# A change to a kernel

A Trainium2 kernel in Tile. Each change is traced through the code before it is run; then its result is given, and at the end why.

## The inputs

From the reference program:

~~~python
D_MODEL = 1024
BATCH = 1
SEQ = 256
DEPTH = 1
HEAD_DIM = 64
MIX_WIDTH = D_MODEL
RWKV_WIDTH = MIX_WIDTH // 2
MOBA_WIDTH = MIX_WIDTH - RWKV_WIDTH
RWKV_HEADS = RWKV_WIDTH // HEAD_DIM
MOBA_HEADS = MOBA_WIDTH // HEAD_DIM
DECAY_LORA = max(32, int(round(1.8 * D_MODEL ** 0.5 / 32)) * 32)
AAA_LORA = max(32, int(round(1.8 * D_MODEL ** 0.5 / 32)) * 32)
GATE_LORA = max(32, int(round(0.6 * D_MODEL ** 0.8 / 32)) * 32)
RWKV_LN_EPS = 64e-5
RWKV_PROJ = 3 * RWKV_WIDTH + DECAY_LORA + AAA_LORA + GATE_LORA
MOBA_PROJ = 3 * MOBA_WIDTH
IN_COLS = RWKV_PROJ + MOBA_PROJ
MOBA_BLOCK = 256
MOBA_TOPK = 3
MOBA_QUERY_CHUNK = 16
N_EXPERTS = 32
TOP_K = 4
D_FF = D_MODEL
SWIGLU_LIMIT = 7.0
SWIGLU_ALPHA = 1.702
EXPERT_ROWS = 128
NORM_EPS = 1e-6
kernel_name = 'hybrid_rwkv7_moba_moe_adaln_block'
~~~

The reference program's inputs, by name, type and shape:

~~~text
x: float32 [1, 256, 1024]
c: float32 [1, 1024]
w_ada: float32 [1, 1024, 6144]
b_ada: float32 [1, 6144]
norm1_g: float32 [1, 1024]
w_in: float32 [1, 1024, 3360]
rwkv_mu: float32 [1, 1824]
rwkv_w0: float32 [1, 512]
rwkv_w_up: float32 [1, 64, 512]
rwkv_a0: float32 [1, 512]
rwkv_a_up: float32 [1, 64, 512]
rwkv_g_up: float32 [1, 160, 512]
rwkv_k_k: float32 [1, 512]
rwkv_k_a: float32 [1, 512]
rwkv_r_k: float32 [1, 8, 64]
rwkv_ln_g: float32 [1, 512]
rwkv_ln_b: float32 [1, 512]
q_norm_g: float32 [1, 64]
k_norm_g: float32 [1, 64]
w_out: float32 [1, 1024, 1024]
norm2_g: float32 [1, 1024]
w_router: float32 [1, 1024, 32]
b_router: float32 [1, 32]
w_gate_up: float32 [1, 32, 1024, 2048]
b_gate_up: float32 [1, 32, 2048]
w_down: float32 [1, 32, 1024, 1024]
b_down: float32 [1, 32, 1024]
~~~

## The kernel

This version passes the check below. Parts that the changes do not touch are left out, as marked.

~~~python
import math
from contextlib import ExitStack
import numpy as np
import concourse.bass as bass
import concourse.tile as tile
from concourse import mybir
from concourse.bass import ds
import concourse._compat as _compat
def _warn_once_fixed(msg, *args, **kwargs):
    kwargs.pop("level", None)
_compat.warn_once_per_call_stack = _warn_once_fixed
_compat.log.warn_once_per_call_stack = _warn_once_fixed
bass.log.warn_once_per_call_stack = _warn_once_fixed
F32 = mybir.dt.float32
F32R = mybir.dt.float32r
I32 = mybir.dt.int32
AF = mybir.ActivationFunctionType
ALU = mybir.AluOpType
AX = mybir.AxisListType
PSUM = bass.MemoryType.PSUM
D = 1024
T = 256
KC = 8
NE = 32
SL = 64
DECAY = math.exp(-0.5)
NORM_EPS = 1e-6
LN_EPS = 64e-5
FIRST = 1000.0
_CST = {}
def _consts():
    cols = []
    def put(name, a):
        a = np.asarray(a, np.float32)
        _CST[name] = (sum(x.shape[1] for x in cols), a.shape[1])
        cols.append(a)
    p = np.arange(128)
    s = p % 64
    j = np.arange(64)
    put("ident", np.eye(128))
    put("tri", (p[:, None] < p[None, :]))
    put("pidx", p[:, None])
    put("slot", np.broadcast_to(FIRST + j[None, :], (128, 64)))
    put("ones", np.ones((128, 1)))
    strict = (s[:, None] < j[None, :]).astype(np.float32)
# ... lines 46 to 62 left out
_CONST = _consts()
NKEEP = 128 + 128 + 64 + 1 + 1
CST_COLS = _CONST.shape[1]
NU = 24
_ORDER = ("..la.........b.......lbldkc.ba.a.acac.aaaalbbbllb.aflb.llabb.bllbl.blgbab..laab.albbablb..blcellbba.alllabl..b"
          "lblblbblblal.llbalb.bb..c.cb.bbabbccbl.c.c.bbbbbbbbb.c.ll..lllllbggggglglglclg.gc.gcl.degd.g.gggcgcgggdcgcdlg."
          "dg.gcglg.dggllgeegd.cellgblggcdgg.dcgedccggcgic..cdccdgdgddgccdg.e..d.ccgh.gd.cdc.gccgdeihceihdidhddc.ejddhil."
          "dicdeddcdidhdd.ic.d.ihdddhi.cdhcicdddhdlihhllijcjdlddddldcddjdfcldjcljdjfddffjj..fddjfffdgdkjhf.djjjjdff..fcjd"
          "jfjfjk.jjdfjj.kkk.fkej.jjkkkk.jkkklkkk........j.d.")
_STREAM = (3, 8, 12, 19, 1, 5, 0, 4, 2, 7, 11, 6, 20, 9, 10, 17, 22, 21, 15, 14, 16, 13, 23, 18, 24, 25, 40, 30, 29, 35, 36, 31, 49, 28, 41, 42, 43, 34, 27, 44, 50, 32, 26, 64, 51, 52, 45, 65, 38, 47, 46, 57, 48, 33, 58, 66, 37, 54, 53, 55, 56, 61, 60, 68, 59, 39, 67, 70, 63, 69, 62, 71, 72)
class Threads:
    def __init__(self):
        self.events = set()
    def step(self, name, t):
        return next(t, StopIteration)
    def run(self, threads, order):
        pending = {}
        for name in order:
            w = pending.get(name)
            assert w is None or w[0] != "wait" or w[1] in self.events, (name, w)
            y = self.step(name, threads[name])
            if y is not None and y is not StopIteration and y[0] == "set":
                self.events.add(y[1])
                y = None
            pending[name] = y
        assert all(pending[n] is StopIteration for n in threads if n != "."), pending
_ROWS = {}
# ... lines 90 to 94 left out
NROW = _n
def body(ctx, tc, cst, x, c, w_ada, b_ada, norm1_g, w_in, rwkv_mu, rwkv_w0, rwkv_w_up, rwkv_a0, rwkv_a_up, rwkv_g_up,
         rwkv_k_k, rwkv_k_a, rwkv_r_k, rwkv_ln_g, rwkv_ln_b, q_norm_g, k_norm_g, w_out, norm2_g, w_router, b_router,
         w_gate_up, b_gate_up, w_down, b_down, out, dbg=None, stop=99):
    nc = tc.nc
    mm = nc.tensor.matmul
    tr = nc.tensor.transpose
    act = nc.scalar.activation
    V = nc.vector
    G = nc.gpsimd
    cp = ctx.enter_context(tc.tile_pool(name="cp", bufs=1))
    up = ctx.enter_context(tc.tile_pool(name="up", bufs=NU // 2))
    sm = ctx.enter_context(tc.tile_pool(name="sm", bufs=2))
    pp = ctx.enter_context(tc.tile_pool(name="pp", bufs=1, space=PSUM))
# ... lines 109 to 111 left out
    def find(wide, kind="f"):
        if not wide:
            for e in live:
                if e[1] == kind and None in e[2]:
                    return e
        if len(live) < NU // 2:
            return ()
        return None
    def U(name, wide=False, kind="f"):
        e = find(wide, kind)
        assert e is not None, (name, [x[1:] for x in live])
        if e == ():
            nsl[0] += 1
            e = [up.tile([128, 4096], F32, name=f"u{nsl[0]}_" + (name if isinstance(name, str) else "_".join(str(z) for z in name)), tag="u"), kind, [None, None]]
            live.append(e)
        if wide:
            e[2] = [name, name]
            return e[0]
        i = e[2].index(None)
        e[2][i] = name
        return e[0][:, i * 2048:(i + 1) * 2048]
    def release(name):
        for e in live:
            if name in e[2]:
                e[2] = [None if x == name else x for x in e[2]]
                if e[2] == [None, None]:
                    live.remove(e)
                return
        raise KeyError(name)
    def S2(name, dims=None):
        t = sm.tile([128, 512], F32, name=name, tag="s2", bufs=8)
        return t
    def PB(name):
        return pp.tile([128, 512], F32, name=name, tag="B", bufs=8)
    def split(t, o, src, n):
        hi = t[:, o:o + n]
        act(hi.bitcast(F32R), src, AF.Copy)
        V.tensor_tensor(out=t[:, o + n:o + 2 * n].bitcast(F32R), in0=src, in1=hi, op=ALU.subtract)
    def mm3(out, a, b, start, stop, **kw):
        for i, (p, q_) in enumerate(((0, 0), (0, 1), (1, 0))):
            mm(out, a[p].bitcast(F32R), b[q_].bitcast(F32R), start=start and i == 0, stop=stop and i == 2, **kw)
    def dump(name, t):
        if dbg is not None and name in dbg:
            nc.gpsimd.dma_start(out=dbg[name], in_=t)
    def dram(ap, offset, dims):
        return bass.AP(tensor=ap.tensor, offset=ap.offset + offset, ap=dims)
    X = U("x").rearrange("p (t d) -> p t d", t=2)
    CK = cp.tile([128, NKEEP], F32, name="cst_k")
    CH = U("cst")
    crow = cp.tile([8, 128], F32, name="crow")
    pack = cp.tile([128, 128], F32, name="pack")
    pack2 = cp.tile([12, 256], F32, name="pack2")
    p2 = cp.tile([128, 24], F32, name="p2")
    V.memset(pack, 0.0)
    wm = U("wm")
    lor = U("lor")
    wr = cp.tile([128, KC, NE], F32, name="wr")
    br = cp.tile([128, NE], F32, name="br")
    bgu = cp.tile([128, 512], F32, name="bgu")
    def cc(name, lo=0, n=None):
        o, w = _CST[name]
        b = o + lo
        e = o + (w if n is None else lo + n)
        return CK[:, b:e] if o < NKEEP else CH[:, b - NKEEP:e - NKEEP]
    ident = cc("ident")
    ones = cc("ones")
    plan = []
    def q(name, fills, slot=1):
        plan.append((name, fills, slot))
    nsm = [0]
    def small(dst, src):
        nsm[0] += 1
        q(("small", nsm[0]), lambda: nc.sync.dma_start(out=dst, in_=src), 0)
    def rows(ap, k0, nk, c0, n):
        return ap[0, k0 * 128:(k0 + nk) * 128, c0:c0 + n].rearrange("(k p) n -> p k n", p=128)
    def ld(src, nk, n):
        def f(t):
            nc.sync.dma_start(out=t[:, 0:nk * n].rearrange("p (k n) -> p k n", k=nk), in_=src)
        return f
    def ada0(part, j):
        def f(t):
            tv = t.rearrange("p (k a n) -> p k a n", k=4, a=2)
            for k in range(4):
                r = (4 * j + k) * 128
                nc.sync.dma_start(out=tv[:, k], in_=dram(w_ada, r * 6 * D + part * 256, [[6 * D, 128], [D, 2], [1, 256]]))
        return f
    def packed(name, ap):
        r0, n = _ROWS[name]
        size = min(int(np.prod(ap.shape)), 128 * n)
        full = size // 128
        small(pack[r0:r0 + full, :], dram(ap, 0, [[128, full], [1, 128]]))
        if size % 128:
            small(pack[r0 + full:r0 + full + 1, 0:size % 128], dram(ap, full * 128, [[128, 1], [1, size % 128]]))
    wu = wm[:, 0:512]
    wg = wm[:, 512:1536].rearrange("p (a n) -> p a n", a=2)
    wx = wm[:, 1536:1792].rearrange("p (k n) -> p k n", k=KC)
    NL = CST_COLS - NKEEP
    lng, lnb = (CH[:, NL + i * 256:NL + (i + 1) * 256].rearrange("p (b n) -> p b n", b=4) for i in range(2))
    WCOL = {"k": 512, "r": 0, "v": 1024}
    small(CK, cst[:, 0:NKEEP])
    small(crow, dram(c, 0, [[128, 8], [1, 128]]))
    for t in range(2):
        small(X[:, t, :], x[0, t * 128:(t + 1) * 128, :])
    def qada0(part):
        for j in range(2):
            q(("ada0", part, j), ada0(part, j))
    def qwin(name, half):
        q(("win", name, half), ld(rows(w_in, half * 4, 4, WCOL[name], 512), 4, 512))
# ... lines 220 to 232 left out
    def second():
        nc.sync.dma_start(out=pack2[0:8, :], in_=dram(b_ada, 3 * D, [[256, 8], [1, 256]]))
        nc.sync.dma_start(out=pack2[8:12, :], in_=dram(norm2_g, 0, [[256, 4], [1, 256]]))
    q(("second",), second, 0)
    for name, ap in (("q_norm_g", q_norm_g), ("k_norm_g", k_norm_g)):
        small(pack[_ROWS[name][0]:_ROWS[name][0] + 1, :].rearrange("p (a b) -> p a b", a=2),
              dram(ap, 0, [[64, 1], [0, 2], [1, 64]]))
    qada0(1)
    qada0(2)
    small(wu[0:64, :], rwkv_w_up[0])
    small(wu[64:128, :], rwkv_a_up[0])
    small(wx, w_in[0, :, 1792:1824].rearrange("(k p) n -> p k n", p=128))
    qwin("k", 1)
    qada0(3)
    small(wg[:, 0, :], rwkv_g_up[0, 0:128, :])
    small(wg[0:32, 1, :], rwkv_g_up[0, 128:160, :])
    small(CH[:, 0:cst.shape[1] - NKEEP], cst[:, NKEEP:])
    qwin("r", 1)
    qwin("v", 1)
    for t, ap in ((lng, rwkv_ln_g), (lnb, rwkv_ln_b)):
        for half in range(2):
            small(t[half * 64:(half + 1) * 64], dram(ap, (1 - half) * 64, [[0, 64], [128, 4], [1, 64]]))
    def qm(name):
        for h in range(2):
            q(("winm", name, h), ld(rows(w_in, h * 4, 4, 1824 + 512 * "qkv".index(name), 512), 4, 512))
    for g in (1, 2):
        for k in range(KC):
            q(("ada", g, k), ld(rows(w_ada, k, 1, g * 2048, 2048), 1, 2048))
            if (g, k) in ((1, 7), (2, 3)):
                qm("q" if g == 1 else "v")
                if g == 1:
                    qm("k")
    small(wr.rearrange("p (a r) n -> p a r n", r=2), w_router[0].rearrange("(a p r) n -> p a r n", p=128, r=2))
    small(br, dram(b_router, 0, [[0, 128], [1, NE]]))
    for i in range(4):
        small(bgu[32 * i:32 * i + 32, :], b_gate_up[0, :, i * 512:(i + 1) * 512])
    for i in range(2):
        q(("wo", "m", i), ld(rows(w_out, 4 + 2 * i, 2, 0, 1024), 2, 1024))
    def wor(i):
        def f(t):
            for half in range(2):
                for q_ in range(2):
                    nc.sync.dma_start(out=t[q_ * 64:(q_ + 1) * 64, half * 1024:(half + 1) * 1024],
                                      in_=dram(w_out, (4 * i + 1 - half + 2 * q_) * 64 * D, [[D, 64], [1, D]]))
        return f
    for i in range(2):
        q(("wo", "r", i), wor(i))
    def gu(e, k):
        return lambda t: nc.sync.dma_start(out=t, in_=w_gate_up[0, e, k * 256:(k + 1) * 256, :].rearrange("(p r) n -> p (r n)", r=2))
    def dn(e, i):
        return lambda t: nc.sync.dma_start(out=t, in_=w_down[0, e, i * 512:(i + 1) * 512, :].rearrange("(p r) n -> p (r n)", r=4))
    def qd(pair, i):
        for e in (2 * pair, 2 * pair + 1):
            q(("dn", e, i), dn(e, i), 2)
    DOWN = 2
# ... lines 288 to 294 left out
    LAST = ((0, 512), (512, 256), (768, 256))
    def dl(e, c0, w, i):
        def f(t):
            kk = 2048 // w
            tv = t.rearrange("p (k n) -> p k n", n=w)
            for h in range(kk // 4):
                r = (i * kk + h * 4) * 128
                nc.sync.dma_start(out=tv[:, h * 4:h * 4 + 4], in_=w_down[0, e, r:r + 512, c0:c0 + w].rearrange("(p r) n -> p r n", r=4))
        return f
    for c0, w in LAST:
        for i in range(w // 256):
            for e in (NE - 2, NE - 1):
                q(("dl", e, c0, i), dl(e, c0, w, i))
    plan[:len(_STREAM)] = [plan[i] for i in _STREAM]
    S = {"next": 0, "wmax": 0}
    mix = Threads()
    H = {"x", "cst", "wm", "lor"}
    W = {}
    held = [0]
    def load_next():
        name, f, slot = plan[S["next"]]
        if slot:
            t = U(name, slot == 2)
            f(t)
            W[name] = t
            held[0] += slot
        else:
            f()
        S["next"] += 1
    def fits():
        slot = plan[S["next"]][2]
        return not slot or find(slot == 2) is not None
    def pump():
        while S["wmax"] and S["next"] < len(plan) and fits() and held[0] + plan[S["next"]][2] <= S["wmax"]:
            load_next()
    def t_load():
        while True:
            if fits():
                load_next()
            yield
    def wmax(n):
        S["wmax"] = n
        pump()
    def done(name):
        W.pop(name)
        held[0] -= 2 if name[0] in ("gu", "dn") else 1
        release(name)
        pump()
    def need(name):
        while name not in W:
            assert fits(), ("no slot", name, H, list(W))
            load_next()
        return W[name]
    def take(name, kind="f", wide=False):
        assert name not in H
        H.add(name)
        return U(name, wide, kind)
    def drop(*names):
        for n in names:
            H.remove(n)
            release(n)
        pump()
# ... lines 357 to 361 left out
    par = cp.tile([128, 128], F32, name="par")
    def pr(name, i=0):
        return par[:, _ROWS[name][0] + i:_ROWS[name][0] + i + 1]
    def prs(name, lo=0, n=None):
        r0, k = _ROWS[name]
        return par[:, r0 + lo:r0 + lo + (k if n is None else n)]
    sc = cp.tile([128, KC], F32, name="sc")
    omu = cp.tile([128, 15], F32, name="omu")
    oka = cp.tile([128, 4], F32, name="oka")
    qg = cp.tile([128, 1], F32, name="qg")
    mhalf = cp.tile([128, 1], F32, name="mhalf")
    V.memset(mhalf, -0.5)
    lbias = cp.tile([128, 1], F32, name="lbias")
    V.memset(lbias, 8.0 * math.log(2.0))
    drk = cp.tile([128, 4, 2], F32, name="drk")
    def parameters(names):
        lo = _ROWS[names[0]][0]
        hi = sum(_ROWS[names[-1]])
        pk = PB("pk")
        tr(pk[:, 0:hi], pack[0:hi], ident[0:hi, 0:hi])
        V.tensor_copy(par[:, lo:hi], pk[:, lo:hi])
    def pairs(t, a, r):
        return t.rearrange("p (a q r) -> p a r q", a=4, r=2)[:, a, r, :]
    def rms(src, dst):
        ss = sm.tile([128, 2], F32, name="rss")
        act(dst, src, AF.Square, accum_out=ss[:, 0:1])
        V.tensor_scalar(ss[:, 0:1], ss[:, 0:1], 1.0 / D, NORM_EPS, op0=ALU.mult, op1=ALU.add)
        G.tensor_tensor(out=ss[:, 1:2], in0=ss[:, 0:1], in1=mhalf, op=ALU.pow)
        V.tensor_scalar(dst, src, ss[:, 1:2], None, op0=ALU.mult)
    def columns(ps, o, a, lo, n):
        for i in range(n):
            mm(ps[:, o + i:o + i + 1], a[:, lo + i * 128:lo + (i + 1) * 128], ones, start=True, stop=True)
    hs = [slice(0, 64), slice(64, 128)]
    ch2 = lambda t: t.rearrange("p b (c n) -> p b c n", c=4)
    q4 = lambda t: t.rearrange("p (a b t) -> p a b t", a=2, b=4)
    E_ = {}
    hT = take("hT").rearrange("p (k t) -> p k t", k=KC)
    xn = take("xn").rearrange("p (t d) -> p t d", t=2)
    m1 = cp.tile([128, 16], F32, name="m1")
    A1 = cp.tile([128, KC], F32, name="A1")
    nsh = [0]
    def evac(dst, ps, mcol, rows=128):
        sh = shifts[nsh[0] % 4]
        nsh[0] += 1
        act(sh[0:rows, 1:257], ps[0:rows], AF.Copy, scale=pr("rwkv_mu", mcol)[0:rows])
        V.scalar_tensor_tensor(dst, ps[0:rows], omu[0:rows, mcol:mcol + 1], sh[0:rows, 0:256], op0=ALU.mult, op1=ALU.add)
# ... lines 408 to 446 left out
    def hparts(k, tok=slice(0, 256)):
        h = E_["hs"][k // 4][:, k // 2 % 2 * 1024:k // 2 % 2 * 1024 + 1024].rearrange("p (a k t) -> p a k t", a=2, k=2)
        return [h[:, a, k % 2, tok] for a in range(2)]
# ... lines 450 to 477 left out
        V.tensor_tensor(out=sc, in0=sc, in1=pk[:, 0:8], op=ALU.mult)
# ... lines 479 to 500 left out
        def bank(name, c_):
            return pss[name][c_ // 2][:, (c_ % 2) * 256:(c_ % 2 + 1) * 256]
        def chunk(name, part, c_):
            w = E_["w", name, part // 2 if name == "lo" else part].rearrange("p (a k n) -> p a k n", a=2, k=4 if name == "lo" else 2)
            for k in (2 * part, 2 * part + 1):
                kw = k % (4 if name == "lo" else 2)
                mm3(bank(name, c_), [w[:, a, kw, c_ * 128:(c_ + 1) * 128] for a in range(2)], hparts(k),
                    start=(k == 0 and c_ % 2 == 0), stop=(k == KC - 1), skip_group_check=True)
# ... lines 509 to 547 left out
    def t_rwkv():
# ... lines 549 to 564 left out
        BK = take("bk").rearrange("p (b c a n) -> p b c a n", a=2, b=4, c=4)
        KRG = [take(f"krg{h}").rearrange("p (b c n) -> p b c n", b=4, c=4) for h in range(2)]
# ... lines 567 to 611 left out
        dec = cp.tile([128, 4, 4], F32, name="dec")
# ... lines 613 to 621 left out
        G.tensor_tensor(out=rkp, in0=r, in1=kp, op=ALU.mult)
# ... lines 623 to 626 left out
        XZ = take("xz").rearrange("p (a n) -> p a n", a=2)
# ... lines 628 to 632 left out
        GB = take("gb").rearrange("p (b c n) -> p b c n", b=4, c=4)
# ... lines 634 to 652 left out
        SB = take("sb").rearrange("p (b c h n) -> p b c h n", b=4, c=4, h=2)
# ... lines 654 to 662 left out
        def half(a, l):
            if len(a.shape) == 3:
                return a.rearrange("p b (i two m) -> p b i two m", two=2, m=2 ** l)[:, :, :, 0, :]
            return a.rearrange("p q c (i two m) -> p q (c i) two m", two=2, m=2 ** l)[:, :, :, 0, :]
        def flip(hh):
            h = hs[hh]
            ps = PB("pyt")
            for q_ in range(8):
                tr(ps[:, q_ * 64:(q_ + 1) * 64], Xi[h, q_, hh].rearrange("p c n -> p (c n)"), ident[h, h])
            act(Yi[:, :, :, hh, :].rearrange("p b g n -> p (b g) n"), ps.rearrange("p (q n) -> p q n", q=8), AF.Copy)
        def sb_part(i):
            ps = PB("psb")
            for c_ in range(4):
                tr(ps[:, c_ * 128:(c_ + 1) * 128], BK[:, i, c_, :, :].rearrange("p a n -> p (a n)"), ident)
            act(SB[:, i].rearrange("p c h n -> p (c h n)"), ps, AF.Copy)
# ... lines 678 to 711 left out
        TT = r.rearrange("p b t -> p (b t)").rearrange("p (b c n) -> p b c n", b=4, c=4)
# ... lines 713 to 722 left out
        E_.update(GB=GB, KRG=KRG, SB=SB, TT=TT, dec=dec, yT=XZ[:, 1, :].rearrange("p (b h t) -> p b h t", b=2, h=2))
        yield "wait", "val"
        yield from chain()
    def t_values():
        yield "wait", "proj"
        YG = take("yg").rearrange("p (a n) -> p a n", a=2)
# ... lines 729 to 763 left out
        E_.update(RS1=RS1, RS2=RS2, bv=bv)
        bon = cp.tile([128, 4, 4], F32, name="bon")
        ps = PB("pbon")
# ... lines 767 to 777 left out
        G.tensor_tensor(out=bv, in0=bv, in1=lnb[:, None, :, :].to_broadcast([128, 4, 4, 64]), op=ALU.add)
        yield
        yield "set", "val"
    def finish(c_, y):
        gT, bv = E_["gT"], E_["bv"]
        st = sm.tile([128, 3, 4], F32, name="gst")
        ysq = S2("ysq")[:, 0:256].rearrange("p (b n) -> p b n", b=4)
        V.tensor_reduce(out=st[:, 0, :], in_=y, axis=AX.X, op=ALU.add)
        V.scalar_tensor_tensor(y, st[:, 0, :, None].to_broadcast([128, 4, 64]), -1.0 / 64, y, op0=ALU.mult, op1=ALU.add)
        act(ysq, y, AF.Square)
        V.tensor_reduce(out=st[:, 1, :], in_=ysq, axis=AX.X, op=ALU.add)
        V.tensor_scalar(st[:, 1, :], st[:, 1, :], 1.0 / 64, LN_EPS, op0=ALU.mult, op1=ALU.add)
        G.tensor_tensor(out=st[:, 2, :], in0=st[:, 1, :], in1=mhalf.to_broadcast([128, 4]), op=ALU.pow)
        V.tensor_tensor(out=y, in0=y, in1=st[:, 2, :, None].to_broadcast([128, 4, 64]), op=ALU.mult)
        V.tensor_tensor(out=y, in0=y, in1=lng, op=ALU.mult)
        V.tensor_tensor(out=y, in0=y, in1=bv[:, c_], op=ALU.add)
        yield
        ps = PB("pyo")
# ... lines 796 to 798 left out
        V.tensor_tensor(out=E_["yT"][:, :, :, tok], in0=ps[:, 0:256].rearrange("p (b h t) -> p b h t", b=2, h=2), in1=gT[:, :, :, tok], op=ALU.mult)
        yield
        yield "set", f"y{c_}"
    def t_finish():
        for c_ in range(4):
            yield "wait", f"c{c_}"
            yield from finish(c_, E_[f"y{c_}"])
            if c_ == 3:
                drop("kr", "yg")
                dump("yT", E_["yT"])
    def chain():
        GB, KRG, SB, TT, dec = (E_[n] for n in ("GB", "KRG", "SB", "TT", "dec"))
        RS1, RS2 = E_["RS1"], E_["RS2"]
        yield
        for c_ in range(4):
# ... lines 814 to 853 left out
    def t_moba():
        yield "wait", "proj"
        yield "slots", 1
        QK = take("qk").rearrange("p (a t n) -> p a t n", a=2, t=2)
        mst = cp.tile([128, 2, 2, 8], F32, name="mst")
        for i, name in enumerate("qkv"):
# ... lines 860 to 870 left out
            for t in range(2):
                if i == 2:
                    if t == 0:
                        MV = take("mv").rearrange("p (a n) -> p a n", a=2)
# ... lines 875 to 888 left out
        QKT = take("qkt").rearrange("p (a b t) -> p a b t", a=2, b=4)
# ... lines 890 to 901 left out
        PBS = take("pbs")
# ... lines 903 to 905 left out
    def t_att(first):
# ... lines 907 to 911 left out
        for p in range(first, 4, 2):
# ... lines 913 to 932 left out
            PT = [S2("PT0"), S2("PT1")]
# ... lines 934 to 946 left out
            for hh in range(2):
                hd = 2 * p + hh
                mm(po[hs[hh], 128:256], vt[:, 1, hd * 64:(hd + 1) * 64], PT[hh][:, 256:384], start=False, stop=True, skip_group_check=True)
            V.tensor_copy(ym[:, p, :], po[:, 0:256])
            yield
        yield "set", f"ym{first}"
    s2 = cp.tile([128, KC], F32, name="s2")
    A2 = cp.tile([128, KC], F32, name="A2")
    g2z = cp.tile([128, D], F32, name="g2z")
    def t_mods():
        GA = None
        for g in (1, 2):
# ... lines 959 to 962 left out
            yield
            nc.sync.dma_start(out=a[0:1, gate], in_=dram(b_ada, (2 if g == 1 else 5) * D, [[D, 1], [1, D]]))
            yield
            for k in range(KC):
# ... lines 967 to 977 left out
            yield
            ps = PB("pcol")
            o = 1024 if g == 1 else 0
            for k in range(KC):
                mm(ps[:, k:k + 1], pairs(a[:, o:o + 1024], k // 2, k % 2), ones, start=True, stop=True)
            if g == 1:
                V.tensor_tensor(out=s2, in0=ps[:, 0:8], in1=p2[:, 0:8], op=ALU.add)
                GA = a.rearrange("p (a n) -> p a n", a=2)
                E_["g1"] = GA[:, 0]
            else:
                V.scalar_tensor_tensor(A2, ps[:, 0:8], 1.0, p2[:, 8:16], op0=ALU.add, op1=ALU.add)
                V.scalar_tensor_tensor(A2, A2, math.sqrt(D), p2[:, 16:24], op0=ALU.mult, op1=ALU.mult)
                tw = S2("tw")[:, 0:KC * NE].rearrange("p (k e) -> p k e", k=KC)
                sw = S2("sw")[:, 0:NE]
                V.tensor_tensor(out=tw, in0=wr, in1=s2[:, :, None].to_broadcast([128, KC, NE]), op=ALU.mult)
                V.tensor_reduce(out=sw, in_=tw.rearrange("p k e -> p e k"), axis=AX.X, op=ALU.add)
                V.tensor_tensor(out=wr, in0=wr, in1=A2[:, :, None].to_broadcast([128, KC, NE]), op=ALU.mult)
                yield
                ps = PB("psw")
                mm(ps[:, 0:NE], ones.to_broadcast([128, 128]), sw, start=True, stop=True)
                V.tensor_tensor(out=br, in0=ps[:, 0:NE], in1=br, op=ALU.add)
            yield
            for n in range(2):
                o = n * 512 if g == 1 else 1024 + n * 512
                ps = PB("pg1")
                mm(ps, ones.to_broadcast([128, 128]), a[:, o:o + 512], start=True, stop=True)
                act(GA[:, 0, n * 512:(n + 1) * 512] if g == 1 else g2z[:, n * 512:(n + 1) * 512], ps, AF.Copy)
                yield
            if g == 2:
                drop("acc2")
            yield "set", f"mod{g}"
    def t_out():
# ... lines 1010 to 1014 left out
        ps = [[PB(f"pwo{n}") for n in range(2)] for t in range(2)]
        def part(t, n, lhs, w, i, start, stop):
            mm(ps[t][n], lhs, w[:, i % 2, n * 512:(n + 1) * 512], start=start, stop=stop)
        for i in range(4):
            yield "wait", f"wo{i}"
            w = need(("wo", "m", i // 2)).rearrange("p (k n) -> p k n", k=2)
            for t in range(2):
                for n in range(2):
                    mm(ps[t][n], ym[:, i, t * 128:(t + 1) * 128], w[:, i % 2, n * 512:(n + 1) * 512], start=(i == 0), stop=False)
                if t == 0:
                    yield
# ... lines 1026 to 1029 left out
        def evac(t, n):
            o = S2("xo")
            xs = X[:, t, n * 512:(n + 1) * 512]
            V.tensor_tensor(out=o, in0=ps[t][n], in1=E_["g1"][:, n * 512:(n + 1) * 512], op=ALU.mult)
            V.tensor_tensor(out=xs, in0=xs, in1=o, op=ALU.add)
            act(o, xs, AF.Square, accum_out=rs_[:, t, 13 + n:14 + n])
        for t in range(2):
            for e in (2 * t, 2 * t + 1):
                yield "wait", f"y{e}"
            for a, b in [(i, n) for i in range(4) for n in range(2)] if t == 0 else [(i, n) for n in range(2) for i in range(4)]:
                if t == 0 and b == 0 or t == 1 and a % 2 == 0:
                    yield "unit", ("wo", "r", a // 2)
                w = need(("wo", "r", a // 2)).rearrange("p (k n) -> p k n", k=2)
                part(t, b, E_["yT"][:, a // 2, a % 2, t * 128:(t + 1) * 128], w, a, False, a == 3)
                if t == 1 and b == 1 and a % 2:
                    done(("wo", "r", a // 2))
                if a == 3:
                    evac(t, b)
                    yield "set", f"x{t}{b}"
        drop("xz", "acc1", "cst")
    rt = cp.tile([128, 2, 6, NE], F32, name="rt")
    lg, msk, tmp, wt_, rk = (rt[:, :, i, :] for i in range(5))
    rs_ = cp.tile([128, 2, 16], F32, name="rs_")
    flg = cp.tile([128, 1], I32, name="flg")
    def t_rank():
        first = prep(0)
        E_["prep"] = first
        E_["steps"] = gate_up(sel(0), lambda k: XG[0][0][:, k, 0:SL], lambda k: unit(0, k), True)
        yield "wait", "mod2"
        for t in range(2):
            plg = PB("plg")
            rn = rs_[:, t, 15:16]
            for n in range(2):
                yield "wait", f"x{t}{n}"
                ps = PB("pxt2")
                for i in range(4):
                    tr(ps[:, i * 128:(i + 1) * 128], pairs(X[:, t, :], 2 * n + i // 2, i % 2), ident)
                h = S2("h2")
                if n:
                    act(h, ps, AF.Copy)
                    V.tensor_scalar(rn, rs_[:, t, 13:14], rs_[:, t, 14:15], D * NORM_EPS, op0=ALU.add, op1=ALU.add)
                    G.tensor_tensor(out=rn, in0=rn, in1=mhalf, op=ALU.pow)
                    if t:
                        act(E_["xn2"][:, 1, :], X[:, 1, :], AF.Identity, scale=rn)
                else:
                    V.tensor_copy(h, ps)
                yield
                for i in range(4):
                    mm(plg[:, 0:NE], h[:, i * 128:(i + 1) * 128], wr[:, n * 4 + i, :], start=(n == 0 and i == 0), stop=(n == 1 and i == 3))
                if n == 0:
                    yield
            if t:
                next(E_["steps"])
            V.scalar_tensor_tensor(lg[:, t, :], plg[:, 0:NE], rn, br, op0=ALU.mult, op1=ALU.add)
            v8 = rs_[:, t, 0:8]
            V.max(out=v8, in_=lg[:, t, :])
            V.scalar_tensor_tensor(msk[:, t, :], lg[:, t, :], v8[:, 3:4], ones.to_broadcast([128, NE]), op0=ALU.is_gt, op1=ALU.mult, accum_out=rs_[:, t, 8:9])
            V.tensor_scalar(tmp[:, t, :], lg[:, t, :], v8[:, 3:4], None, op0=ALU.is_equal)
            V.tensor_tensor_scan(wt_[:, t, :], ones.to_broadcast([128, NE]), tmp[:, t, :], 0.0, op0=ALU.mult, op1=ALU.add)
            V.tensor_scalar(rs_[:, t, 9:10], rs_[:, t, 8:9], -1.0, 4.5, op0=ALU.mult, op1=ALU.add)
            V.scalar_tensor_tensor(tmp[:, t, :], wt_[:, t, :], rs_[:, t, 9:10], tmp[:, t, :], op0=ALU.is_lt, op1=ALU.mult)
            V.tensor_tensor(out=msk[:, t, :], in0=msk[:, t, :], in1=tmp[:, t, :], op=ALU.add)
            yield
            ps = PB("prk")
            if t:
                mm(ps[:, 0:NE], ones.to_broadcast([128, 128]), msk[:, 0, :], start=True, stop=False)
            mm(ps[:, 0:NE], cc("tri"), msk[:, t, :], start=(t == 0), stop=True)
            V.scalar_tensor_tensor(rk[:, t, :], ps[:, 0:NE], FIRST, msk[:, t, :], op0=ALU.add, op1=ALU.mult)
            if t == 0:
                yield "slots", 1
                E_["xn2"] = take("xn2").rearrange("p (t d) -> p t d", t=2)
                act(E_["xn2"][:, 0, :], X[:, 0, :], AF.Identity, scale=rn)
            next(first)
            yield
    def weights():
        for t in range(2):
            v8 = rs_[:, t, 0:8]
            V.tensor_scalar(rs_[:, t, 10:11], v8[:, 0:1], -1.0, None, op0=ALU.mult)
            act(wt_[:, t, :], lg[:, t, :], AF.Exp, bias=rs_[:, t, 10:11])
            V.scalar_tensor_tensor(wt_[:, t, :], wt_[:, t, :], 1.0, msk[:, t, :], op0=ALU.mult, op1=ALU.mult, accum_out=rs_[:, t, 11:12])
            V.reciprocal(rs_[:, t, 12:13], rs_[:, t, 11:12])
            V.tensor_scalar(wt_[:, t, :], wt_[:, t, :], rs_[:, t, 12:13], None, op0=ALU.mult)
        dump("lg", lg)
        dump("wt", wt_)
        dump("rk", rk)
    def counts():
        ps = PB("pcn")
        for t in range(2):
            mm(ps[:, 0:NE], ones.to_broadcast([128, 128]), msk[:, t, :], start=(t == 0), stop=(t == 1))
        V.tensor_reduce(out=rs_[:, 0, 13:14], in_=ps[:, 0:NE], axis=AX.X, op=ALU.max)
        V.tensor_scalar(rs_[:, 0, 14:15], rs_[:, 0, 13:14], SL + 0.5, None, op0=ALU.is_gt)
        V.tensor_copy(flg, rs_[:, 0, 14:15])
    def bias_load():
        bd = take("bd")[0:32, 0:1024]
        E_["bd"] = bd
        nc.sync.dma_start(out=bd, in_=b_down[0])
    def biases():
        bd = E_["bd"]
        V.tensor_tensor(out=bd, in0=bd, in1=g2z[0:32, :], op=ALU.mult)
        for t in range(2):
            ps = PB("pwt")
            tr(ps[0:NE, 0:128], wt_[:, t, :], ident)
            wT = S2("wT")[0:NE, 0:128]
            V.tensor_copy(wT, ps[0:NE, 0:128])
            yield
# ... lines 1135 to 1140 left out
        drop("bd")
    def gather(ranks, into, S2=S2, PB=PB):
        n = len(ranks) * SL
        oh = S2("oh").rearrange("p (t n) -> p t n", t=2)
        for t in range(2):
            for i, rank in enumerate(ranks):
                V.tensor_scalar(oh[:, t, i * SL:(i + 1) * SL], cc("slot"), rank[t], None, op0=ALU.is_equal)
            yield
        xg_ = into()
        xn2 = E_["xn2"]
        for k in range(KC):
# ... lines 1152 to 1154 left out
            if k % 2:
                act(xg_[:, k, 0:n], ps[:, 0:n], AF.Identity, scale=A2[:, k:k + 1], bias=s2[:, k:k + 1])
            else:
                V.tensor_scalar(xg_[:, k, 0:n], ps[:, 0:n], A2[:, k:k + 1], s2[:, k:k + 1], op0=ALU.mult, op1=ALU.add)
            yield
    def spread(ranks, weights, ct, S2=S2, PB=PB):
        n = len(ranks) * SL
        ow = S2("ow")
        for t in range(2):
            for b in range(len(ranks)):
                V.tensor_scalar(ow[:, t * 128 + b * SL:t * 128 + (b + 1) * SL], cc("slot"), ranks[b][t], weights[b][t], op0=ALU.is_equal, op1=ALU.mult)
        yield
        ps = PB("pct")
        for t in range(2):
            tr(ps[0:n, t * 128:(t + 1) * 128], ow[:, t * 128:t * 128 + n], ident)
        V.tensor_copy(ct[0:n], ps[0:n, 0:256])
        yield
    def gate_up(sel, xl, wk, apart=False, S2=S2, PA=lambda name: [PB(name + "0"), PB(name + "1")]):
        ps = PA("pgu")
        for a in range(2):
            for h in range(2):
                mm(ps[a][hs[h], :], sel(2 * a + h), bgu, start=True, stop=False, skip_group_check=True)
        if apart:
            yield None
        for k in range(KC):
            w = wk(k)
            for a in range(2):
                for h in range(2):
                    mm(ps[a][hs[h], :], xl(k), w[:, a * 1024 + h * 512:a * 1024 + (h + 1) * 512], start=False, stop=(k == KC - 1), skip_group_check=True)
            if k < KC - 1:
                yield None
        gt = S2("gt")
        ut = S2("ut")
        V.tensor_scalar(gt, ps[0], 7.0, None, op0=ALU.min)
        act(gt, gt, AF.Silu, scale=1.702)
        V.tensor_scalar(ut, ps[1], 7.0, -7.0, op0=ALU.min, op1=ALU.max)
        V.scalar_tensor_tensor(ut, ut, 1.0, gt, op0=ALU.add, op1=ALU.mult)
        yield ut
    def turn(ut, S2=S2, PB=PB):
        pt = PB("pat")
        for f in range(4):
            tr(pt[:, f * 128:(f + 1) * 128], ut.rearrange("p (q r) -> p r q", r=4)[:, f], ident)
        at = S2("at")
        act(at, pt, AF.Copy, scale=1.0 / 1.702)
        return at.rearrange("p (f h s) -> p f h s", f=4, h=2)
    def down(ats, wk, pz):
        for j in range(KC):
            w = [wk(b, j) for b in range(len(ats))]
            for n in range(2):
                for b, at in enumerate(ats):
                    mm(pz[n][hs[b], :], at[:, j % 4, j // 4, :], w[b][:, n * 512:(n + 1) * 512], start=(j == 0), stop=(j == KC - 1), skip_group_check=True)
            yield
    def scaled(pz, n, z):
        for i in range(2):
            V.tensor_tensor(out=z[i][0:n], in0=pz[i][0:n], in1=g2z[0:n, i * 512:(i + 1) * 512], op=ALU.mult)
    def combine(t, ct, z, n, ps):
        for i in range(2):
            mm(ps[i], ct[0:n, t * 128:(t + 1) * 128], z[i][0:n], start=True, stop=True)
        for i in range(2):
            xs = X[:, t, i * 512:(i + 1) * 512]
            V.tensor_tensor(out=xs, in0=ps[i], in1=xs, op=ALU.add)
    def overflow():
        xg_ = take("ovx").rearrange("p (k n) -> p k n", k=KC)
        wt2 = [take("ovw0"), take("ovw1")]
        scr = take("ovs")
        ov = scr[:, 1536:1584]
        ct = scr[:, 1792:2048]
        zz = [scr[:, 512:1024], scr[:, 1024:1536]]
        at_ = {"oh": (1024, 256), "ow": (1280, 256), "gt": (0, 512), "at": (0, 512), "ut": (512, 512)}
        def o2(name):
            return scr[:, at_[name][0]:sum(at_[name])]
        pa, pb = [PB("ova0"), PB("ova1")], PB("ovb")
        env = {"S2": o2, "PB": lambda name: pb}
        halves = pa
        bs = scr[:, 1600:1604]
        junk = scr[:, 1664:1728]
        flag = nc.values_load(flg[0:1, 0:1], min_val=0, max_val=1)
        with tc.If(flag > 0):
            cnt = ov[:, 0:1]
            V.memset(cnt, FIRST)
            with tc.For_i(0, NE, 1) as e:
                rank = [ov[:, 1 + t:2 + t] for t in range(2)]
                weight = [ov[:, 3 + t:4 + t] for t in range(2)]
                eq = ov[:, 8:40]
                V.tensor_scalar(eq, cc("slot")[:, 0:NE], cnt, None, op0=ALU.is_equal)
                for t in range(2):
                    V.scalar_tensor_tensor(junk[:, 0:NE], rk[:, t, :], 1.0, eq, op0=ALU.mult, op1=ALU.mult, accum_out=rank[t])
                    V.scalar_tensor_tensor(junk[:, NE:2 * NE], wt_[:, t, :], 1.0, eq, op0=ALU.mult, op1=ALU.mult, accum_out=weight[t])
                for i in range(4):
                    V.tensor_scalar(ov[:, 40:41], cnt, 32.0 * i - FIRST, None, op0=ALU.add)
                    V.tensor_scalar(bs[:, i:i + 1], cc("pidx"), ov[:, 40:41], None, op0=ALU.is_equal)
                for off in range(SL, T, SL):
                    for t in range(2):
                        V.tensor_scalar(rank[t], rank[t], -float(SL), None, op0=ALU.add)
                    for _ in gather([rank], lambda: xg_, **env):
                        pass
                    for _ in spread([rank], [weight], ct, **env):
                        pass
                    def wk(k):
                        w = wt2[k % 2]
                        nc.sync.dma_start(out=w, in_=w_gate_up[0, ds(e, 1), k // 2 * 256:k // 2 * 256 + 256, :].rearrange("a (p r) n -> r (a p) n", r=2)[k % 2])
                        return w
                    def wd(b, j):
                        w = wt2[(j // 2) % 2].rearrange("p (k n) -> p k n", k=2)
                        if j % 2 == 0:
                            nc.sync.dma_start(out=w, in_=w_down[0, ds(e, 1), j // 4 * 512:j // 4 * 512 + 512, :].rearrange("a (p q k) n -> q p (a k) n", p=128, k=2)[j // 2 % 2])
                        return w[:, j % 2]
                    for ut in gate_up(lambda i: bs[:, i:i + 1].to_broadcast([128, SL]), lambda k: xg_[:, k, 0:SL], wk, S2=o2, PA=lambda name: pa):
                        pass
                    for _ in down([turn(ut, **env)], wd, halves):
                        pass
                    scaled(halves, SL, zz)
                    for t in range(2):
                        combine(t, ct, zz, SL, halves)
                V.tensor_scalar(cnt, cnt, 1.0, None, op0=ALU.add)
        drop("ovx", "ovw0", "ovw1", "ovs")
    groups = [[0, 1]] + [list(range(i, min(i + 4, NE))) for i in range(2, NE, 4)]
    XG = {}
    def ranks(e):
        return [rk[:, t, e:e + 1] for t in range(2)]
    def prep(g):
        def into():
            t = take(f"xg{g}").rearrange("p (k n) -> p k n", k=KC)
            for i, e in enumerate(groups[g]):
                XG[e] = (t, i, g)
            return t
        yield from gather([ranks(e) for e in groups[g]], into)
    def unit(e, k):
        return need(("gu", e, k // 2))[:, k % 2 * 2048:k % 2 * 2048 + 2048]
    def sel(e):
        return lambda c_: ident[:, c_ * 32 + e:c_ * 32 + e + 1].to_broadcast([128, SL])
    class Pair:
        def __init__(self, pair):
            self.es = (2 * pair, 2 * pair + 1)
            self.at = [None, None]
        def turn(self, b, ut):
            self.at[b] = turn(ut)
        def start(self):
            self.pz = [PB("pz0"), PB("pz1")]
            self.steps = down(self.at, lambda b, j: need(("dn", self.es[b], j // 4)).rearrange("p (k n) -> p k n", k=4)[:, j % 4], self.pz)
        def down(self, j):
            next(self.steps)
            if j % 4 == 3:
                for e in self.es:
                    done(("dn", e, j // 4))
        def spread(self):
            self.ct = sm.tile([128, 256], F32, name="ct", bufs=2)
            return spread([ranks(e) for e in self.es], [[wt_[:, t, e:e + 1] for t in range(2)] for e in self.es], self.ct)
        def scaled(self):
            self.z = [S2("z0"), S2("z1")]
            scaled(self.pz, 128, self.z)
        def combine(self, t):
            combine(t, self.ct, self.z, 128, [PB("pcb0"), PB("pcb1")])
# ... lines 1308 to 1394 left out
        V.tensor_tensor(out=z[:, 0:w], in0=pz[:, 0:w], in1=g2z[:, c0:c0 + w], op=ALU.mult)
# ... lines 1396 to 1401 left out
_NAMES = ['x', 'c', 'w_ada', 'b_ada', 'norm1_g', 'w_in', 'rwkv_mu', 'rwkv_w0', 'rwkv_w_up', 'rwkv_a0', 'rwkv_a_up',
          'rwkv_g_up', 'rwkv_k_k', 'rwkv_k_a', 'rwkv_r_k', 'rwkv_ln_g', 'rwkv_ln_b', 'q_norm_g', 'k_norm_g', 'w_out',
          'norm2_g', 'w_router', 'b_router', 'w_gate_up', 'b_gate_up', 'w_down', 'b_down']
def kernel(**inputs):
# ... lines 1406 to 1411 left out
    args = {k[3:]: nc.dram_tensor(k, a.shape, mybir.dt.from_np(a.dtype), kind="ExternalInput").ap() for k, a in arrays.items()}
    out = nc.dram_tensor("out_0", (1, T, D), F32, kind="ExternalOutput").ap()
# ... lines 1414 to 1418 left out
~~~

## The check

Each version is built for the chip and then run in the instruction-level simulator with its race detector on. The run must end, and the outputs must be finite and agree with the reference within bounds. A version can fail by a data race, a semaphore race, a deadlock, NaN or inf, wrong values, a read of memory that it has not written, or a refusal by the build. The simulator fills memory that was never written with NaN and refuses most reads of bytes that still belong to an earlier tile. Tile gives a tile its slot at its first write; tiles of one tag take their slots in the order in which the code first writes them, while other ready work may be reordered; a deadlock over slots is found when the kernel is built.

## Change 1, to the kernel above

~~~diff
--- before.py
+++ after.py
@@ -69,7 +69,7 @@
           "dg.gcglg.dggllgeegd.cellgblggcdgg.dcgedccggcgic..cdccdgdgddgccdg.e..d.ccgh.gd.cdc.gccgdeihceihdidhddc.ejddhil."
           "dicdeddcdidhdd.ic.d.ihdddhi.cdhcicdddhdlihhllijcjdlddddldcddjdfcldjcljdjfddffjj..fddjfffdgdkjhf.djjjjdff..fcjd"
           "jfjfjk.jjdfjj.kkk.fkej.jjkkkk.jkkklkkk........j.d.")
-_STREAM = (3, 8, 12, 19, 1, 5, 0, 4, 2, 7, 11, 6, 20, 9, 10, 17, 22, 21, 15, 14, 16, 13, 23, 18, 24, 25, 40, 30, 29, 35, 36, 31, 49, 28, 41, 42, 43, 34, 27, 44, 50, 32, 26, 64, 51, 52, 45, 65, 38, 47, 46, 57, 48, 33, 58, 66, 37, 54, 53, 55, 56, 61, 60, 68, 59, 39, 67, 70, 63, 69, 62, 71, 72)
+_STREAM = (3, 8, 12, 19, 1, 5, 0, 4, 2, 7, 11, 6, 20, 9, 10, 17, 22, 21, 15, 14, 16, 13, 23, 18, 24, 25, 40, 30, 29, 35, 36, 31, 49, 28, 41, 42, 43, 34, 27, 44, 50, 32, 26, 64, 51, 52, 45, 38, 47, 46, 57, 48, 33, 58, 37, 54, 53, 55, 56, 61, 60, 59, 39, 66, 63, 65, 62, 67, 68)
 class Threads:
     def __init__(self):
         self.events = set()
@@ -158,16 +158,15 @@
     X = U("x").rearrange("p (t d) -> p t d", t=2)
     CK = cp.tile([128, NKEEP], F32, name="cst_k")
     CH = U("cst")
-    crow = cp.tile([8, 128], F32, name="crow")
-    pack = cp.tile([128, 128], F32, name="pack")
-    pack2 = cp.tile([12, 256], F32, name="pack2")
+    packs = cp.tile([128, 1024], F32, name="packs", tag="bgu")
+    pack, pack2, crow = packs[:, 0:128], packs[0:12, 128:384], packs[0:8, 384:512]
     p2 = cp.tile([128, 24], F32, name="p2")
     V.memset(pack, 0.0)
     wm = U("wm")
     lor = U("lor")
     wr = cp.tile([128, KC, NE], F32, name="wr")
     br = cp.tile([128, NE], F32, name="br")
-    bgu = cp.tile([128, 512], F32, name="bgu")
+    pick = cp.tile([128, 64], F32, name="pick")
     def cc(name, lo=0, n=None):
         o, w = _CST[name]
         b = o + lo
@@ -264,8 +263,6 @@
                     qm("k")
     small(wr.rearrange("p (a r) n -> p a r n", r=2), w_router[0].rearrange("(a p r) n -> p a r n", p=128, r=2))
     small(br, dram(b_router, 0, [[0, 128], [1, NE]]))
-    for i in range(4):
-        small(bgu[32 * i:32 * i + 32, :], b_gate_up[0, :, i * 512:(i + 1) * 512])
     for i in range(2):
         q(("wo", "m", i), ld(rows(w_out, 4 + 2 * i, 2, 0, 1024), 2, 1024))
     def wor(i):
@@ -984,6 +981,10 @@
                 V.tensor_tensor(out=s2, in0=ps[:, 0:8], in1=p2[:, 0:8], op=ALU.add)
                 GA = a.rearrange("p (a n) -> p a n", a=2)
                 E_["g1"] = GA[:, 0]
+                for d in range(2):
+                    for i in range(2):
+                        nc.sync.dma_start(out=GA[64 * d + 32 * i:64 * d + 32 * i + 32, 1].rearrange("p (j n) -> p j n", j=2),
+                                          in_=dram(b_gate_up, i * 512, [[2 * D, 32], [D, 2], [1, 512]]))
             else:
                 V.scalar_tensor_tensor(A2, ps[:, 0:8], 1.0, p2[:, 8:16], op0=ALU.add, op1=ALU.add)
                 V.scalar_tensor_tensor(A2, A2, math.sqrt(D), p2[:, 16:24], op0=ALU.mult, op1=ALU.mult)
@@ -992,6 +993,11 @@
                 V.tensor_tensor(out=tw, in0=wr, in1=s2[:, :, None].to_broadcast([128, KC, NE]), op=ALU.mult)
                 V.tensor_reduce(out=sw, in_=tw.rearrange("p k e -> p e k"), axis=AX.X, op=ALU.add)
                 V.tensor_tensor(out=wr, in0=wr, in1=A2[:, :, None].to_broadcast([128, KC, NE]), op=ALU.mult)
+                bg = cp.tile([128, 1024], F32, name="bgu", tag="bgu")
+                E_["bgu"] = bg.rearrange("p (j n) -> p j n", j=2)
+                act(bg.bitcast(F32R), GA[:, 1], AF.Copy)
+                V.tensor_tensor(out=bg[64:128].bitcast(F32R), in0=GA[64:128, 1], in1=bg[64:128], op=ALU.subtract)
+                V.tensor_tensor(out=pick, in0=ident[:, 0:64], in1=ident[:, 64:128], op=ALU.add)
                 yield
                 ps = PB("psw")
                 mm(ps[:, 0:NE], ones.to_broadcast([128, 128]), sw, start=True, stop=True)
@@ -1047,7 +1053,7 @@
                     evac(t, b)
                     yield "set", f"x{t}{b}"
         drop("xz", "acc1", "cst")
-    rt = cp.tile([128, 2, 6, NE], F32, name="rt")
+    rt = cp.tile([128, 2, 5, NE], F32, name="rt")
     lg, msk, tmp, wt_, rk = (rt[:, :, i, :] for i in range(5))
     rs_ = cp.tile([128, 2, 16], F32, name="rs_")
     flg = cp.tile([128, 1], I32, name="flg")
@@ -1169,11 +1175,14 @@
             tr(ps[0:n, t * 128:(t + 1) * 128], ow[:, t * 128:t * 128 + n], ident)
         V.tensor_copy(ct[0:n], ps[0:n, 0:256])
         yield
+    def both(o, t):
+        G.tensor_copy(o.bitcast(F32R).rearrange("p (h n) -> p h n", h=2), t[:, :, None].to_broadcast([128, 2, SL]))
+        return o.bitcast(F32R)
     def gate_up(sel, xl, wk, apart=False, S2=S2, PA=lambda name: [PB(name + "0"), PB(name + "1")]):
         ps = PA("pgu")
+        s_ = sel()
         for a in range(2):
-            for h in range(2):
-                mm(ps[a][hs[h], :], sel(2 * a + h), bgu, start=True, stop=False, skip_group_check=True)
+            mm(ps[a], s_, E_["bgu"][:, a, :].bitcast(F32R), start=True, stop=False, skip_group_check=True)
         if apart:
             yield None
         for k in range(KC):
@@ -1226,7 +1235,8 @@
         pa, pb = [PB("ova0"), PB("ova1")], PB("ovb")
         env = {"S2": o2, "PB": lambda name: pb}
         halves = pa
-        bs = scr[:, 1600:1604]
+        bs = scr[:, 1600:1602]
+        bsel = S2("sel")[:, 0:2 * SL]
         junk = scr[:, 1664:1728]
         flag = nc.values_load(flg[0:1, 0:1], min_val=0, max_val=1)
         with tc.If(flag > 0):
@@ -1240,9 +1250,11 @@
                 for t in range(2):
                     V.scalar_tensor_tensor(junk[:, 0:NE], rk[:, t, :], 1.0, eq, op0=ALU.mult, op1=ALU.mult, accum_out=rank[t])
                     V.scalar_tensor_tensor(junk[:, NE:2 * NE], wt_[:, t, :], 1.0, eq, op0=ALU.mult, op1=ALU.mult, accum_out=weight[t])
-                for i in range(4):
-                    V.tensor_scalar(ov[:, 40:41], cnt, 32.0 * i - FIRST, None, op0=ALU.add)
-                    V.tensor_scalar(bs[:, i:i + 1], cc("pidx"), ov[:, 40:41], None, op0=ALU.is_equal)
+                for i in range(2):
+                    for d in range(2):
+                        V.tensor_scalar(ov[:, 40 + d:41 + d], cnt, 64.0 * d + 32.0 * i - FIRST, None, op0=ALU.add)
+                        V.tensor_scalar(ov[:, 42 + d:43 + d], cc("pidx"), ov[:, 40 + d:41 + d], None, op0=ALU.is_equal)
+                    V.tensor_tensor(out=bs[:, i:i + 1], in0=ov[:, 42:43], in1=ov[:, 43:44], op=ALU.add)
                 for off in range(SL, T, SL):
                     for t in range(2):
                         V.tensor_scalar(rank[t], rank[t], -float(SL), None, op0=ALU.add)
@@ -1259,7 +1271,7 @@
                         if j % 2 == 0:
                             nc.sync.dma_start(out=w, in_=w_down[0, ds(e, 1), j // 4 * 512:j // 4 * 512 + 512, :].rearrange("a (p q k) n -> q p (a k) n", p=128, k=2)[j // 2 % 2])
                         return w[:, j % 2]
-                    for ut in gate_up(lambda i: bs[:, i:i + 1].to_broadcast([128, SL]), lambda k: xg_[:, k, 0:SL], wk, S2=o2, PA=lambda name: pa):
+                    for ut in gate_up(lambda: both(bsel, bs), lambda k: xg_[:, k, 0:SL], wk, S2=o2, PA=lambda name: pa):
                         pass
                     for _ in down([turn(ut, **env)], wd, halves):
                         pass
@@ -1282,7 +1294,7 @@
     def unit(e, k):
         return need(("gu", e, k // 2))[:, k % 2 * 2048:k % 2 * 2048 + 2048]
     def sel(e):
-        return lambda c_: ident[:, c_ * 32 + e:c_ * 32 + e + 1].to_broadcast([128, SL])
+        return lambda: both(S2("sel")[:, 0:2 * SL], pick[:, e:e + 33:32])
     class Pair:
         def __init__(self, pair):
             self.es = (2 * pair, 2 * pair + 1)
~~~

### Trace

1. The diff, hunk by hunk.
 - `_STREAM`: 73 entries become 69.
 - `crow`, `pack` and `pack2` become slices of one tile `packs` [128,1024] with tag "bgu" in pool `cp` (bufs=1). The old `bgu` [128,512] goes and `pick` [128,64] arrives.
 - The four `small(bgu...)` loads go.
 - `t_mods`, g=1: four DMAs of `b_gate_up` into `GA[...,1]`.
 - `t_mods`, g=2: tile `bg` (tag "bgu"), an `act` Copy, a subtract, and `pick`.
 - `rt` shrinks from 6 to 5 planes.
 - `both` is new, and `gate_up` issues one F32R matmul per `a` in place of two fp32 ones.
 - `overflow`: `bs` has 2 columns, `bsel` comes from tag "s2", and `ov` columns 40 to 43 are used.
 - `sel(e)` builds a tile.

2. Does the new stream name the same fills? Counted back from `br`: `wr` is 63, `br` 64, the old `bgu` loads 65-68, `("wo","m")` 69-70 and `("wo","r")` 71-72. The new tuple drops 65, 66, 68, 67 and turns 70, 69, 71, 72 into 66, 65, 67, 68. All other entries keep their order, so `plan[:69]` is a permutation of the same fills.

3. The unchanged `_ORDER` advances `t_load`, one `load_next()` per "." step when `fits()`. With four slot-0 fills gone, later fills can start up to four "." steps earlier. Could a `take` then hit `assert e is not None`? The first removed fill stood at stream position 47, so everything before it is unmoved. After it, weights may claim a half slot sooner. The occupancy depends on left-out takes and drops, so no number can be formed. The effect is limited to four fills, and `fits()` bounds each fill. This stays open as a modest risk.

4. Space in `cp`, per partition. Removed: `crow` 512, `pack` 512, `pack2` 1024, `bgu` 2048 and one `rt` plane pair 256, which is 4352 bytes. Added: `packs`/`bg` sharing one 4096-byte slot and `pick` 256, which is 4352. Net zero.

5. Tag "bgu" holds `packs` first, then `bg`. `packs` is written first by `V.memset(pack, 0.0)`. `bg` is written first by `act(bg.bitcast(F32R), GA[:, 1], AF.Copy)`, which must wait for every accessor of `packs`. Does any access to `packs` come later in the code's order? The loads into it have plan indices up to 21 (`second` is 19, the norm gains 20-21), all within the first 24 stream entries. Its readers are `parameters` and the left-out `crow` and `pack2` readers. `p2` is already read at g=1 (`in1=p2[:, 0:8]`), so the transposes of `pack2` precede. The remaining `parameters` call sites are left out; those for RWKV and the query/key gains feed projection-time work. No printed line closes a slot cycle.

6. Are slices of `packs` read unwritten? `pack` is columns 0-127 and memset whole. `pack2` is rows 0-11, columns 128-383, filled by both DMAs of `second`. `crow` is rows 0-7, columns 384-511, filled by `small(crow, ...)`. The ranges are disjoint, and columns 512 on have no reader.

7. The four DMAs at g=1 write `GA[:,1]`, which is `a[:, 1024:2048]`. Just before, the column sums read `pairs(a[:, 1024:2048], ...)`. That is a write after read on a tracked tile, so Tile orders it. The later gate loop at g=1 reads `a[:, 0:512]` and `a[:, 512:1024]` only. Rows: d in 0,1 and i in 0,1 give starts 0, 32, 64, 96 with 32 rows each, so all 128 rows and 1024 columns are written. Element: row 64d+32i+e, column j·512+n holds `b[e, j*1024 + i*512 + n]`.

8. Is `GA[:,1]` still alive when g=2 reads it? `GA` is not reassigned at g=2, and `acc1` is dropped only in `t_out` after `x11` is set. Letter "k" occurs 17 times; `t_rank` has 16 yields plus its end, also 17. So "k" is `t_rank`, and its second step, in "dgdkjhf", requires `mod2`. All of `t_mods` up to `yield "set"` therefore lies before that point. Letter "j", matching `t_out`, runs on to "j.d." near the end. The `bg` reads precede the drop.

9. Values in `bg`: rows 0-63 hold the rounded bias, and rows 64-127 after the subtract hold `GA - hi`, the same split as `split` makes. The in-place subtract waits on the ScalarE write through Tile, and both its SBUF inputs start at partition 64. The Trainium skill's VectorE page warns about inputs in different quadrants; here they share one. All of `bg` is written through F32R views.

10. Selector: `pick[p,c]` is 1 when p mod 64 = c. `pick[:, e:e+33:32]` gives columns e and e+32; at e=31 that is 31 and 63, inside 64. `both` expands these to columns h·64+s. Output row h·64+s then sums rows 32h+e (high) and 64+32h+e (low) of `bgu[:, a]`, giving `b[e, a*1024+h*512+n]`, what the old `sel(2 * a + h)` gave.

11. PSUM: the old code used `start=True` on two halves of one bank, the new one on all 128 partitions. Following matmuls write `ps[a][hs[h]]` with `start=False`. By the Trainium skill's PSUM page, the first matmul clears the bank on all four quadrants and sets bits on its columns, so the later halves add. Output is 512 fp32, one bank.

12. `both` runs on GpSimd, SBUF to SBUF, with no PSUM operand. Each tile that `sel(e)` builds takes an "s2" slot (8), is written once, and is read by two matmuls with no other S2 write in between. Does it overfill? In the same `gate_up`, `gt` and `ut` are later live together, so other tiles already had to leave two slots there. That is an indication, not a count for every caller; the interleaving in the pair loop is left out.

13. First use: `E_["steps"]` is lazy. Its first `next` sits under `if t:` in `t_rank`, after `wait mod2`, so `E_["bgu"]` and `pick` exist.

14. Overflow: `cnt` is 1000+e, so `ov[:, 40+d]` is 64d+32i+e. The two equality columns add into `bs[:, i]`, one at 32i+e and one at 64+32i+e. Columns 40-43 lie beyond `eq` (8-39) and within 48. `bs` at 1600-1601 is clear of `junk` at 1664. `bsel` is first written inside the loop before its matmuls, as `scr` is.

15. `rt` with five planes matches `range(5)`; no printed line uses plane 5.

16. Weighing: values, layout, space and lifetimes agree. What remains is slot pressure from earlier loads, "s2" count, and builder acceptance of the stepped slice and F32R writes on GpSimd. The riskiest new access is the g=2 read of `GA[:,1]`, closed by `t_rank`'s `yield "wait", "mod2"` against the late `drop("xz", "acc1", "cst")`. The forecast is a pass.

Verdict before the run: it passes the check (chance of passing: 81 in 100).

### Result

The version passed the check.

## Why change 1 passed

A near version was refused by the build:

~~~text
ValueError: Not enough space for pool "sm" with 18.1875 kb per partition, max_allocated=0 in MemoryType.SB. There was 16 kb per partition left
  Pool allocated at kernel.py:107
  line 1425, in kernel: with tile.TileContext(nc) as tc, ExitStack() as ctx:
~~~

From that version to this one (the hunks that bear on the fault; 5 others are left out):

~~~diff
--- before.py
+++ after.py
@@ -159,7 +159,6 @@
     CK = cp.tile([128, NKEEP], F32, name="cst_k")
     CH = U("cst")
-    crow = cp.tile([8, 128], F32, name="crow")
-    pack = cp.tile([128, 128], F32, name="pack")
-    pack2 = cp.tile([12, 256], F32, name="pack2")
+    packs = cp.tile([128, 1024], F32, name="packs", tag="bgu")
+    pack, pack2, crow = packs[:, 0:128], packs[0:12, 128:384], packs[0:8, 384:512]
     p2 = cp.tile([128, 24], F32, name="p2")
     V.memset(pack, 0.0)
@@ -168,5 +167,4 @@
     wr = cp.tile([128, KC, NE], F32, name="wr")
     br = cp.tile([128, NE], F32, name="br")
-    bgu = cp.tile([128, 2, 512], F32, name="bgu")
     pick = cp.tile([128, 64], F32, name="pick")
     def cc(name, lo=0, n=None):
@@ -996,8 +994,9 @@
                 V.tensor_reduce(out=sw, in_=tw.rearrange("p k e -> p e k"), axis=AX.X, op=ALU.add)
                 V.tensor_tensor(out=wr, in0=wr, in1=A2[:, :, None].to_broadcast([128, KC, NE]), op=ALU.mult)
-                bg = bgu.rearrange("p j n -> p (j n)")
+                bg = cp.tile([128, 1024], F32, name="bgu", tag="bgu")
+                E_["bgu"] = bg.rearrange("p (j n) -> p j n", j=2)
                 act(bg.bitcast(F32R), GA[:, 1], AF.Copy)
                 V.tensor_tensor(out=bg[64:128].bitcast(F32R), in0=GA[64:128, 1], in1=bg[64:128], op=ALU.subtract)
-                V.tensor_tensor(out=pick.bitcast(F32R), in0=ident[:, 0:64], in1=ident[:, 64:128], op=ALU.add)
+                V.tensor_tensor(out=pick, in0=ident[:, 0:64], in1=ident[:, 64:128], op=ALU.add)
                 yield
                 ps = PB("psw")
@@ -1055,9 +1054,8 @@
                     yield "set", f"x{t}{b}"
         drop("xz", "acc1", "cst")
-    rt = cp.tile([128, 2, 6, NE], F32, name="rt")
+    rt = cp.tile([128, 2, 5, NE], F32, name="rt")
     lg, msk, tmp, wt_, rk = (rt[:, :, i, :] for i in range(5))
     rs_ = cp.tile([128, 2, 16], F32, name="rs_")
     flg = cp.tile([128, 1], I32, name="flg")
-    bsel = cp.tile([128, 2], F32, name="bsel")
     def t_rank():
         first = prep(0)
~~~

The easiest place to break was SBUF space. Pool `sm` needs 18624 bytes per partition: eight "s2" tiles of 2048, two `ct` of 1024, and `rss` and `gst` padded to 32 and 64 bytes, two each. That is exactly the message's 18.1875 kb. With 16 kb left (taken as exact), the near version was 2240 bytes short.

It kept `crow` (512), `pack` (512), `pack2` (1024) and a separate `bgu` [128, 2, 512] (4096): 6144 bytes. Here `packs` and the later `bg` share tag "bgu" in a bufs=1 pool, so one 4096-byte slot serves both and 2048 bytes return. `rt` with five planes returns 256, and dropping the `bsel` tile returns 32 if padded. The sum is 2336, leaving 96 bytes. The shared slot alone, even with `bsel`, gives 2080, so the `rt` cut is needed too.

The sharing holds because `packs` is staging data: its fills are all in the first 24 stream entries, and `bg` is first written at g=2 by `act(bg.bitcast(F32R), GA[:, 1], AF.Copy)`. Tile orders that write behind the last access of `packs`. The rule that decides is the message's space limit; the sharing rule is Tile's tag rule.

On a chip. No chip run of this version is shown, and a pass in the simulator leaves that open.

The trace in hindsight. The forecast was right. Step 4 decided it: 4352 bytes removed and 4352 added, which the recount confirms, and the near run shows how little room there was. Step 5 closed the lifetime side of that sharing. One aside, in step 14, is false: `scr` is first written by `V.memset(cnt, FIRST)`, before the `For_i` loop and not inside it; nothing in the forecast rests on it. Step 16 named the g=2 read of `GA[:,1]` as the riskiest access; the near run points to the space count of step 4. Step 3 (slot pressure), step 5 (remaining `parameters` calls) and step 12 ("s2" count) rested partly on left-out lines. The result settles these for the build and simulator, as well as the stepped `pick` slice and the F32R write on GpSimd that step 16 left open.

To carry over. When a change enlarges a resident tile in a nearly full SBUF, add up each pool's padded bytes. Where a shared bufs=1 tag pays for it, check that the older tile's last access comes before the newer tile's first write.
